# A change to a kernel

A Trainium2 kernel in Tile. Each change is traced through the code before it is run; then its result is given, and at the end why.

## The inputs

From the reference program:

~~~python
D_MODEL = 1024
BATCH = 1
SEQ = 256
DEPTH = 2
D_MIX = D_MODEL
GLA_HEADS = 4
GLA_DK = 64
GLA_DV = 128
GLA_QK = GLA_HEADS * GLA_DK
GLA_WIDTH = GLA_HEADS * GLA_DV
GLA_LOWRANK = 16
GLA_TAU = 16.0
GLA_CHUNK = 64
SSD_HEADS = 8
SSD_HEADDIM = 64
SSD_WIDTH = SSD_HEADS * SSD_HEADDIM
SSD_GROUPS = 2
SSD_STATE = 64
SSD_BC = SSD_GROUPS * SSD_STATE
SSD_CONV = 4
SSD_CONV_DIM = SSD_WIDTH + 2 * SSD_BC
SSD_CHUNK = 128
D_FF = 3584
N_EXPERTS = 8
TOP_K = 2
EPS = 1e-6
IN_SIZES = (GLA_QK, GLA_QK, GLA_WIDTH, GLA_WIDTH, GLA_LOWRANK,
            SSD_WIDTH, SSD_WIDTH, SSD_BC, SSD_BC, SSD_HEADS)
IN_SPLITS = [int(s) for s in np.cumsum(IN_SIZES)[:-1]]
D_IN_PROJ = int(sum(IN_SIZES))
kernel_name = "hybrid_gla_ssd_adaln_moe_trunk"
~~~

The reference program's inputs, by name, type and shape:

~~~text
x: float32 [1, 256, 1024]
c: float32 [1, 1024]
ada_w: float32 [2, 1024, 6144]
ada_b: float32 [2, 6144]
norm1_w: float32 [2, 1024]
w_in: float32 [2, 1024, 2840]
gla_a_w: float32 [2, 16, 256]
gla_a_b: float32 [2, 256]
gla_norm_w: float32 [2, 128]
conv_w: float32 [2, 4, 768]
conv_b: float32 [2, 768]
dt_bias: float32 [2, 8]
a_log: float32 [2, 8]
d_skip: float32 [2, 8]
ssd_norm_w: float32 [2, 512]
w_out: float32 [2, 1024, 1024]
norm2_w: float32 [2, 1024]
ffn_w_gate: float32 [1, 1024, 3584]
ffn_w_up: float32 [1, 1024, 3584]
ffn_w_down: float32 [1, 3584, 1024]
router_w: float32 [1, 1024, 8]
moe_w_gate: float32 [1, 8, 1024, 3584]
moe_w_up: float32 [1, 8, 1024, 3584]
moe_w_down: float32 [1, 8, 3584, 1024]
final_norm_w: float32 [1024]
~~~

## The kernel

This version passes the check below. Parts that the changes do not touch are left out, as marked.

~~~python
from collections import deque
from contextlib import ExitStack
import concourse.bass as bass
import concourse.tile as tile
from concourse import mybir
from concourse._compat import with_exitstack
F = mybir.dt.float32
R = mybir.dt.float32r
BF = mybir.dt.bfloat16
I32 = mybir.dt.int32
U32 = mybir.dt.uint32
AF = mybir.ActivationFunctionType
OP = mybir.AluOpType
AX = mybir.AxisListType
P = 128
D = 1024
DK = D // P
NL = 2
# ... lines 19 to 21 left out
NE = 8
EPS = 1e-6
# ... lines 24 to 28 left out
def trunk(ctx: ExitStack, tc: tile.TileContext, a: dict, out: bass.AP):
    nc = tc.nc
    pe, dve, act, pool, sp = nc.tensor, nc.vector, nc.scalar, nc.gpsimd, nc.sync
    const = ctx.enter_context(tc.tile_pool(name="const", bufs=1))
    wpool = ctx.enter_context(tc.tile_pool(name="wpool", bufs=NH))
    main = ctx.enter_context(tc.tile_pool(name="main", bufs=1))
    psum = ctx.enter_context(tc.tile_pool(name="psum", bufs=1, space=bass.MemoryType.PSUM))
    ctx.enter_context(tc.manual_schedule())
    uid = [0]
    def nm(s):
        uid[0] += 1
        return f"{s}_{uid[0]}"
    def ps_mm():
        return psum.tile([P, 512], F, name=nm("mm"), tag="mm", bufs=3)
    def ps_t():
        return psum.tile([P, 512], F, name=nm("pt"), tag="t", bufs=1)
    def ps_y():
        return psum.tile([P, 2, 512], F, name=nm("y"), tag="y", bufs=2)
    def halves_of(t):
        return slice(t * P, (t + 1) * P)
    plan = []
    state = {"dma": 0, "next": 0, "part": None, "out": 0, "hold": False}
    raws, ready, later = {}, deque(), deque()
    def w_item(view, shape):
        plan.append(("w", view, shape))
    def ada_item(l, j, i):
        plan.append(("ada", (l, j, i), [2, D]))
    def pump():
        n = sum(1 for i in raws if i >= state["next"])
        while n < RAW and state["dma"] < len(plan):
            i = state["dma"]
            kind, what, shape = plan[i]
# ... lines 61 to 63 left out
            if kind == "ada":
                l, j, k = what
                view = a["ada_w"][l, k * 256:(k + 1) * 256, j * D:(j + 1) * D].rearrange("(k p) n -> p k n", p=P)
            elif kind == "adah":
                l, j, hf, k = what
                c0 = j * D + hf * 512
                view = a["ada_w"][l, k * 512:(k + 1) * 512, c0:c0 + 512].rearrange("(k p) n -> p k n", p=P)
# ... lines 71 to 76 stand in the diff
    def split_half(r, shape, i):
        n = shape[0] // 2
        src = r[:, i * n:(i + 1) * n]
        h = wpool.tile([P, n] + shape[1:], R, name=nm("wh"), tag="wh", bufs=NH)
        act.activation(h, src, AF.Copy)
        lo = wpool.tile([P, n] + shape[1:], R, name=nm("wl"), tag="wl", bufs=NH)
        dve.tensor_tensor(lo, src, h.bitcast(F), op=OP.subtract)
        return i * n, n, h, lo
    def fill(limit=99):
        while limit and state["out"] < NH and state["next"] < len(plan):
            i = state["next"]
            kind, what, shape = plan[i]
            if kind == "bar":
                return
            r = raws[i]
            if kind == "w":
                if state["part"] is None:
                    ready.append(split_half(r, shape, 0))
                    state["part"] = 1
                    state["out"] += 1
                    limit -= 1
                    continue
                ready.append(split_half(r, shape, 1))
                state["part"] = None
                state["out"] += 1
                limit -= 1
            elif kind == "ada":
                ada_sum(*what, r)
            else:
                ada_half_sum(*what, r)
            state["next"] += 1
            del raws[i]
            pump()
    def pass_bar():
        assert plan[state["next"]][0] == "bar"
        state["next"] += 1
        pump()
        fill()
    def w_next():
        return ready.popleft()
    def w_done(n=1):
# ... lines 118 to 120 left out
        if not state["hold"]:
            fill()
    first = main.tile([P, 512], F, name="first", tag="rt", bufs=2)
    prow, brow, c_rows, jp = first[:102, 0:P], first[:96, P:256], first[:DK, 256:384], first[:, 384:512].bitcast(I32)
    sp.dma_start(c_rows, a["c"].rearrange("b (k p) -> (b k) p", p=P))
    x = main.tile([P, 2, D], F, name="x")
    for t in range(2):
        act.dma_start(x[:, t, :], a["x"][0, t * P:(t + 1) * P, :])
    pool.iota(jp, pattern=[[1, P]], base=0, channel_multiplier=-1)
    ident = const.tile([P, P], F, name="ident")
    dve.tensor_scalar(ident, jp, 0.0, None, op0=OP.is_equal)
    mhalf = const.tile([P, 8], F, name="mhalf")
    pool.memset(mhalf, -0.5)
# ... lines 134 to 140 stand in the diff
        sp.dma_start(brow, a["ada_b"].rearrange("l (s p) -> (l s) p", p=P))
        r0 = 0
        for name, n in (("norm1_w", 16), ("norm2_w", 16), ("gla_norm_w", 2), ("ssd_norm_w", 8), ("conv_b", 12)):
            sp.dma_start(prow[r0:r0 + n, :], a[name].rearrange("l (k p) -> (l k) p", p=P))
            r0 += n
        sp.dma_start(prow[r0:r0 + 48, :], a["conv_w"].rearrange("l w (k p) -> (l w k) p", p=P))
    for l in range(NL):
        pool.dma_start(sw[:, l, :, 0:16], a["w_in"][l, :, 1536:1552].rearrange("(k p) n -> p k n", p=P))
        pool.dma_start(sw[:, l, :, 16:24], a["w_in"][l, :, 2832:2840].rearrange("(k p) n -> p k n", p=P))
# ... lines 150 to 156 stand in the diff
    pcol = const.tile([P, 102], F, name="pcol")
    bcol = const.tile([P, 2, 6, DK], F, name="bcol")
    mods = const.tile([P, NL, 6, DK], F, name="mods")
    msum = const.tile([P, NL, 6, DK], F, name="msum")
    pt = ps_t()
    pe.transpose(pt[:, :DK], c_rows, ident[:DK, :DK])
    act.activation(s_col, pt[:, :DK], AF.Silu)
    tri = const.tile([P, P], F, name="tri")
    dve.tensor_scalar(tri, jp, 0.0, None, op0=OP.is_ge)
    strib = const.tile([P, P], BF, name="strib")
    dve.tensor_scalar(strib, jp, 0.0, None, op0=OP.is_gt)
    btri = const.tile([P, P], F, name="btri")
# ... lines 169 to 171 left out
    onesb = const.tile([P, P], BF, name="onesb")
    pool.memset(onesb, 1.0)
    iota_s = const.tile([P, P], F, name="iota_s")
# ... lines 175 to 178 left out
    def make_cols():
        p = ps_t()
        pe.transpose(p[:, :102], prow, ident[:102, :102])
        pe.transpose(p[:, 128:224], brow, ident[:96, :96])
        dve.tensor_copy(pcol, p[:, :102])
        dve.tensor_copy(bcol.rearrange("p l j k -> p (l j k)"), p[:, 128:224])
    wide = {}
    def mult_add(acc, w, k):
        if k == 0:
            dve.tensor_scalar(acc, w, s_col[:, k:k + 1], None, op0=OP.mult)
        else:
            dve.scalar_tensor_tensor(acc, w, s_col[:, k:k + 1], acc, op0=OP.mult, op1=OP.add)
    def ada_cols(l, j, hf):
        ks = slice(4 * hf, 4 * hf + 4)
        p = ps_t()
        for k in range(4):
            pe.transpose(p[:, k * P:(k + 1) * P], wide[l, j][:, hf, k * P:(k + 1) * P], ident)
        junk = main.tile([P, 512], F, name=nm("rt"), tag="rt", bufs=2)
        for k in range(4):
            act.activation(junk[:, k * P:(k + 1) * P], p[:, k * P:(k + 1) * P], AF.Copy,
# ... lines 199 to 208 stand in the diff
                later.popleft()()
            wide[l, j] = main.tile([P, 2, 512], F, name=nm("acc"), tag="adaacc", bufs=1)
        acc = wide[l, j].rearrange("p h n -> p (h n)")
        for kk in range(2):
            mult_add(acc, r[:, kk], 2 * i + kk)
        if i == 3:
            later.append(lambda: None)
            later.append(lambda: ada_cols(l, j, 0))
            later.append(lambda: ada_cols(l, j, 1))
    def mm3(ps, xh, xl, wh, wl, start, stop):
        pe.matmul(ps, xh, wh, start=start, stop=False)
        pe.matmul(ps, xl, wh, start=False, stop=False)
        pe.matmul(ps, xh, wl, start=False, stop=stop)
    def row_bcast(col):
        row = main.tile([P, D], F, name=nm("row"), tag="row", bufs=1)
        for hf in range(2):
            p = ps_mm()
            for k in range(4):
                kk = hf * 4 + k
                pe.matmul(p[:, k * P:(k + 1) * P], col[:, kk:kk + 1].to_broadcast([P, P]), ident,
                          start=True, stop=True)
            act.activation(row[:, hf * 512:(hf + 1) * 512], p, AF.Copy)
        return row
    def rstd(ss, n, width):
        r = main.tile([P, n], F, name=nm("rs"), tag="rs", bufs=4)
# ... lines 234 to 261 stand in the diff
                dve.tensor_scalar(tmp[:, k], src[:, k], scale[k], None, op0=OP.mult)
            else:
                act.activation(dst_h[:, k], src[:, k], AF.Identity, scale=scale[k], bias=shift[k])
                dve.tensor_scalar(tmp[:, k], src[:, k], scale[k], shift[k], op0=OP.mult, op1=OP.add)
        dve.tensor_tensor(dst_l, tmp, dst_h.bitcast(F), op=OP.subtract)
    def new_hT():
        h = main.tile([P, DK, 256], R, name=nm("hTh"), tag="hTh")
        lo = main.tile([P, DK, 256], R, name=nm("hTl"), tag="hTl")
        return h, lo
    def norm_cols(l, base, jsc, hf):
        am = main.tile([P, 4], F, name=nm("amh"), tag="amh", bufs=2)
        b0 = base + l * 8 + 4 * hf
# ... lines 274 to 293 stand in the diff
    def last_parts(k0s):
        parts = []
        for k0 in k0s:
            for _ in range(2):
# ... lines 298 to 338 stand in the diff
    cst = const.tile([P, NE], F, name="cst")
    def router_consts():
        dve.scalar_tensor_tensor(am, mods[:, 1, 4], 1.0, pcol[:, 24:32], op0=OP.add, op1=OP.mult)
        dve.tensor_tensor(rwa, rw, am[:, :, None].to_broadcast([P, DK, NE]), op=OP.mult)
        p = ps_t()
        for k in range(DK):
            pe.matmul(p[:, :NE], mods[:, 1, 3, k:k + 1].to_broadcast([P, P]), rw[:, k], start=k == 0, stop=k == 7)
        dve.tensor_copy(cst, p[:, :NE])
    def wview(l, c0, c1, k0, k1):
        return a["w_in"][l, k0 * P:k1 * P, c0:c1].rearrange("(k p) n -> p k n", p=P)
    def tok_part(ps, hT, t, part, base=0):
        k0, n, wh, wl = part
        for k in range(n):
            kk = base + k0 + k
            mm3(ps, hT[0][:, kk, halves_of(t)], hT[1][:, kk, halves_of(t)], wh[:, k], wl[:, k], kk == 0, kk == 7)
    def col_part(pss, hT, part, base=0):
        k0, n, wh, wl = part
        for ct, ps in enumerate(pss):
            cs = slice(ct * P, (ct + 1) * P)
            for k in range(n):
                kk = base + k0 + k
                mm3(ps, wh[:, k, cs], wl[:, k, cs], hT[0][:, kk], hT[1][:, kk], kk == 0, kk == 7)
    def first_t0(pss, held):
        def go(hT):
            pss.extend([ps_mm(), ps_mm()])
            for _ in range(2):
                part = w_next()
                held.append(part)
                tok_part(pss[0], hT, 0, part, 0)
        return go
    def first_rest(pss, held, hT):
        for part in held:
            tok_part(pss[1], hT, 1, part, 0)
            w_done()
        for _ in range(2):
            part = w_next()
            for t in range(2):
                tok_part(pss[t], hT, t, part, 4)
            w_done()
    def mixer(l, mp, hT, pz, held):
        swh = mp.tile([P, DK, 24], R, name=nm("swh"), tag="swh")
        swl = mp.tile([P, DK, 24], R, name=nm("swl"), tag="swl")
        def small_split():
            act.activation(swh, sw[:, l], AF.Copy)
            dve.tensor_tensor(swl, sw[:, l], swh.bitcast(F), op=OP.subtract)
        def q_parts(n, base):
            for _ in range(n):
# ... lines 386 to 404 stand in the diff
                    for t in range(2):
# ... lines 406 to 411 stand in the diff
            small_split()
        else:
            small_split()
# ... lines 415 to 434 stand in the diff
        pool.memset(qep, 0.0)
        xin = mp.tile([P, 6, 259], F, name=nm("xin"), tag="xm", bufs=1)
        pool.memset(xin[:, :, 0:3], 0.0)
        att = []
        for t in range(2):
            z_t = mp.tile([P, 4, P], F, name=nm("attm"), tag=f"attm{t}")
            pool.memset(z_t, 0.0)
            att.append(z_t)
# ... lines 443 to 445 left out
        for c in range(3):
            z_t = mp.tile([P, 4, P], F, name=nm("spad"), tag=f"spad{c}")
            pool.memset(z_t, 0.0)
            s_pad.append(z_t)
        s_ssd = mp.tile([P, 512], F, name=nm("sssd"), tag="sssd")
        pool.memset(s_ssd, 0.0)
# ... lines 452 to 459 stand in the diff
            pe.matmul(pl[:, t * 256:(t + 1) * 256], alrT[:, halves_of(t)], gaw[:, l], start=True, stop=True)
        la = mp.tile([P, 2, 256], F, name=nm("la"), tag="a2", bufs=4)
        lf = la.rearrange("p t d -> p (t d)")
        dta = mp.tile([P, 2, 8], F, name=nm("dta"), tag="dta")
        act.activation(dta, dtt, AF.Abs)
        act.activation(dta, dta, AF.Exp, scale=-1.0)
        act.activation(dta, dta, AF.Ln, bias=ones[:, 0:1])
        act.activation(lf, pl, AF.Abs)
        act.activation(lf, lf, AF.Exp, scale=-1.0)
        act.activation(lf, lf, AF.Ln, bias=ones[:, 0:1])
        dve.scalar_tensor_tensor(dtt, dtt, 0.0, dta, op0=OP.max, op1=OP.add)
        dve.tensor_tensor(dta, dtt, negA[:, l][:, None, :].to_broadcast([P, 2, 8]), op=OP.mult)
        dve.scalar_tensor_tensor(lf, pl, 0.0, lf, op0=OP.min, op1=OP.subtract)
        q_parts(2 if l else 1, 4)
        qkT = mp.tile([P, 4, 256], F, name=nm("qkT"), tag="q4", bufs=2)
        for j in range(2):
            act.activation(qkT[:, 2 * j:2 * j + 2], pq[j][:, :, :256], AF.Copy)
        px = [ps_y(), ps_y()]
        def x_part(base):
            col_part([px[ct // 2][:, ct % 2, :256] for ct in range(4)], hT, w_next(), base)
            w_done()
        x_part(0)
        pb = ps_mm()
        pbv = pb.rearrange("p (d t) -> p d t", d=2)
        for dt_ in range(2):
            for t in range(2):
                pe.matmul(pbv[:, dt_, halves_of(t)], la[:, t, halves_of(dt_)], btri, start=True, stop=True)
        pcum = ps_t()
# ... lines 488 to 495 left out
        act.activation(enb, pbv, AF.Exp, scale=-1.0)
# ... lines 497 to 506 left out
        for dt_ in range(2):
            for c in range(3):
                cs = slice(c * 64, (c + 1) * 64)
# ... lines 510 to 549 left out
        pv = [ps_mm(), ps_mm()]
        ees = []
        def v_part(ps, base):
            part = w_next()
# ... lines 554 to 585 left out
        mg = mp.tile([P, 2, D], F, name=nm("mg"), tag="xm", bufs=1)
# ... lines 587 to 596 left out
        def contrib(c, p):
# ... lines 598 to 600 left out
            for dt_ in range(2):
                for b in range(2):
                    ps_ = slice(b * 64, (b + 1) * 64)
                    src = p[ps_, dt_ * 256 + b * P:dt_ * 256 + (b + 1) * P]
# ... lines 605 to 619 left out
            junk = main.tile([P, 4, P], F, name=nm("rt"), tag="rt", bufs=2)
# ... lines 621 to 639 left out
        for t in range(2):
            gm = mp.tile([P, 2, P], F, name=nm("gm"), tag="gm", bufs=1)
# ... lines 642 to 666 left out
        def ssd_norm(t):
            yt = yts[t]
            dve.tensor_tensor(yt, yt, sz[:, t], op=OP.mult)
            ss = mp.tile([P, 1], F, name=nm("yss"), tag="yss", bufs=2)
            act.activation(mg[:, t, 512:1024], yt, AF.Square, accum_out=ss)
            r = rstd(ss, 1, 512.0)
            dve.tensor_scalar(mg[:, t, 512:1024], yt, r, None, op0=OP.mult)
        pst = ps_t()
        pe.matmul(pst, btok, xdl, start=True, stop=True)
        for g in range(2):
            ps_ = slice(g * 64, (g + 1) * 64)
            act.activation(s_ssd[ps_, g * 256:(g + 1) * 256], pst[ps_, g * 256:(g + 1) * 256], AF.Copy)
# ... lines 679 to 681 left out
        pyi = ps_mm()
        pe.matmul(pyi, xc[:, 5, halves_of(1)], s_ssd, start=True, stop=True)
        yi = mp.tile([P, 512], F, name=nm("yi"), tag="a2", bufs=4)
        dve.tensor_tensor(yi.rearrange(h8, h=8), pyi.rearrange(h8, h=8),
                          ecum[:, 1, :, None].to_broadcast([P, 8, 64]), op=OP.mult)
        dve.tensor_tensor(yts[1], yts[1], yi, op=OP.add)
# ... lines 688 to 690 left out
        sg = mp.tile([P, 2, 512], F, name=nm("sg"), tag="sg")
        for t in range(2):
            act.activation(sg[:, t], pg[t], AF.Silu)
        gla_out(1, ps_mm())
        mT = new_hT()
# ... lines 696 to 702 stand in the diff
            dve.tensor_tensor(mg[:, t, 0:512], mg[:, t, 0:512], sg[:, t], op=OP.mult)
        g1 = row_bcast(mods[:, l, 2])
        py = [ps_y(), ps_y()]
        for i in range(4):
            k, n, wh, wl = w_next()
            for t in range(2):
                down_part(py, t, mT, (4 + 2 * (i // 2) + k, wh, wl), i == 0, False)
# ... lines 710 to 712 left out
        return py, g1, mT
    def glu(fp, hT, nt, ys, c0=0, at=None, tail=False, first=None):
        pend = None
        none = lambda c, pos: None
        at = at or none
        def product(c):
            pss = [ps_mm() for _ in range(nt)]
            for i in range(4):
                k0, n, wh, wl = w_next()
                for t in range(nt):
                    tok_part(pss[t], hT, t, (k0, n, wh, wl), 4 * (i // 2))
                w_done()
            return pss
        def transp(hs, ths, t):
            p = ps_t()
            for k in range(4):
                pe.transpose(p[:, k * P:(k + 1) * P], hs[t][:, k * P:(k + 1) * P], ident)
            pv = p.rearrange("p (k t) -> p k t", k=4)
# ... lines 731 to 736 left out
        def down(c, ths):
            for i in range(4):
                k, n, wh, wl = w_next()
# ... lines 740 to 771 left out
        for hf in range(2):
            for _ in range(2):
                k0, n, wh, wl = w_next()
# ... lines 775 to 797 left out
    def moe(mo, ys, row, mT):
        l = 1
        acc = mo.tile([P, 2, D], F, name="acc")
        fnw = mo.tile([P, D], F, name="fnw")
        pool.dma_start(fnw, dram(a["final_norm_w"], 0, [[0, P], [1, D]]))
        xnh = mo.tile([P, 2, D], R, name="xnh")
        xnl = mo.tile([P, 2, D], R, name="xnl")
        lgT = mo.tile([NE, 256], F, name="lgT")
        lg = mo.tile([P, 2, 8], F, name="lg")
        mx = mo.tile([P, 2, 8], F, name="mx")
        ix = mo.tile([P, 2, 8], U32, name="ix")
        ixf = mo.tile([P, 2, 8], F, name="ixf")
        oh = mo.tile([P, 2, 2, 8], F, name="oh")
        pr = mo.tile([P, 2, 2], F, name="pr")
        m = mo.tile([P, 2, 8], F, name="m")
        mb = mo.tile([P, 2, 8], BF, name="mb")
        gates = mo.tile([P, 2, 8], F, name="gates")
        pos = mo.tile([P, 2, 8], F, name="pos")
        cnt = mo.tile([P, 8], F, name="cnt")
# ... lines 817 to 849 stand in the diff
            pe.transpose(p[:, t * 8:(t + 1) * 8], lgT[:, halves_of(t)], ident[:NE, :NE])
        for t, r in enumerate((r0, r1)):
            dve.scalar_tensor_tensor(lg[:, t], p[:, t * 8:(t + 1) * 8], r, cst, op0=OP.mult, op1=OP.add)
        for t in range(2):
            dve.max(mx[:, t], lg[:, t])
# ... lines 855 to 857 left out
        for t in range(2):
            dve.tensor_tensor(oh[:, t], iota_s[:, None, :8].to_broadcast([P, 2, 8]),
                              ixf[:, t, 0:2, None].to_broadcast([P, 2, 8]), op=OP.is_equal)
        dve.tensor_tensor(mb, oh[:, :, 0], oh[:, :, 1], op=OP.add)
        pp = ps_mm()
        pe.matmul(pp[:, 0:8], strib, mb[:, 0], start=True, stop=True)
        pe.matmul(pp[:, 8:16], strib, mb[:, 1], start=True, stop=False)
        pe.matmul(pp[:, 8:16], onesb, mb[:, 0], start=False, stop=True)
# ... lines 866 to 872 stand in the diff
            dve.tensor_reduce(cmx, cnt, axis=AX.X, op=OP.max)
            dve.tensor_scalar(cmi, cmx, float(-P), 0.0, op0=OP.add, op1=OP.max)
            for t in range(2):
                dve.tensor_tensor(pr[:, t, 1:2], mx[:, t, 1:2], mx[:, t, 0:1], op=OP.subtract)
            act.activation(pr[:, :, 1:2], pr[:, :, 1:2], AF.Exp)
            dve.tensor_scalar(pr[:, :, 0:1], pr[:, :, 1:2], 1.0, None, op0=OP.add)
            dve.reciprocal(pr[:, :, 0:1], pr[:, :, 0:1])
            dve.tensor_tensor(pr[:, :, 1:2], pr[:, :, 1:2], pr[:, :, 0:1], op=OP.mult)
            for t in range(2):
                dve.tensor_scalar(gates[:, t], oh[:, t, 0], pr[:, t, 0:1], None, op0=OP.mult)
                dve.scalar_tensor_tensor(gates[:, t], oh[:, t, 1], pr[:, t, 1:2], gates[:, t], op0=OP.mult, op1=OP.add)
        xgh = main.tile([P, 2, DK, P], R, name="xgh", tag="hTh")
        xgl = main.tile([P, 2, DK, P], R, name="xgl", tag="hTl")
        def slots(e, base):
            pm = mo.tile([P, 2, P], R, name=nm("pm"), tag="pm", bufs=2)
            if base:
                sl = mo.tile([P, 2], F, name=nm("sl"), tag="sl", bufs=2)
                dve.tensor_scalar(sl, pos[:, :, e], float(-base), None, op0=OP.add)
# ... lines 891 to 894 left out
        def gather(e, pm, hf):
            p = ps_mm()
            for k in range(4):
                kk = hf * 4 + k
                for i, src in enumerate((xnh, xnl)):
# ... lines 900 to 902 left out
            ks = slice(4 * hf, 4 * hf + 4)
# ... lines 904 to 906 left out
        def slots_T(pm):
            pT = mo.tile([P, 2, P], R, name=nm("pT"), tag="pT", bufs=2)
            p = ps_t()
            for t in range(2):
                pe.transpose(p[:, t * P:(t + 1) * P], pm[:, t].bitcast(F), ident)
            dve.tensor_copy(pT, p[:, :256].rearrange("p (t s) -> p t s", t=2))
            return pT
        def y_split(y, hf, row=None):
            yh = mo.tile([P, 512], R, name=nm("yh"), tag="yh", bufs=2)
            yl = mo.tile([P, 512], R, name=nm("yl"), tag="yl", bufs=2)
            src = y[:, hf]
            if row is not None:
                src = main.tile([P, 512], F, name=nm("rt"), tag="rt", bufs=2)
                dve.tensor_tensor(src, y[:, hf], row[:, hf * 512:(hf + 1) * 512], op=OP.mult)
            act.activation(yh, src, AF.Copy)
            dve.tensor_tensor(yl, src, yh.bitcast(F), op=OP.subtract)
            return yh, yl
        def combine(e, pT, yhl, hf, first, dst):
            hs = slice(hf * 512, (hf + 1) * 512)
            for t in range(2):
                p = ps_mm()
# ... lines 928 to 930 left out
                if first:
                    dve.tensor_scalar(dst[:, t, hs], p, g, None, op0=OP.mult)
                else:
                    dve.scalar_tensor_tensor(dst[:, t, hs], p, g, dst[:, t, hs], op0=OP.mult, op1=OP.add)
        def combine_x(e, pT, y):
            for hf in range(2):
                combine(e, pT, y_split(y, hf, g2), hf, False, x)
# ... lines 938 to 950 stand in the diff
            for hf in range(2):
# ... lines 952 to 961 stand in the diff
        pT = slots_T(pm)
        state["hold"] = False
        fill()
        g2 = None
        prev = None
        for e in range(NE):
            y = ps_y()
            nxt = {}
            def at(c, where):
# ... lines 971 to 973 left out
                if e == 0 and (c, where) == (1, "g"):
                    g2 = row_bcast(mods[:, l, 5])
                if prev is not None:
# ... lines 977 to 980 left out
                    if (c, where) == (0, "u"):
                        combine(pe_, ppT, nxt["y0"], 0, pe_ == 0, acc)
                    if (c, where) == (1, "g"):
                        combine(pe_, ppT, nxt["y1"], 1, pe_ == 0, acc)
                if e + 1 < NE:
# ... lines 986 to 993 left out
                elif (c, where) in ((2, "g"), (3, "g")):
                    t = c - 2
                    for hf in range(2):
                        hs = slice(hf * 512, (hf + 1) * 512)
                        dve.tensor_tensor(acc[:, t, hs], acc[:, t, hs], g2[:, hs], op=OP.mult)
                        dve.tensor_tensor(x[:, t, hs], x[:, t, hs], acc[:, t, hs], op=OP.add)
            glu(mo, (xgh[:, e % 2], xgl[:, e % 2]), 1, [y], at=at)
# ... lines 1001 to 1003 left out
        finish()
        wg, wu, wd = a["moe_w_gate"][0], a["moe_w_up"][0], a["moe_w_down"][0]
        over = nc.values_load(cmi[0:1, 0:1], min_val=0, max_val=P)
        with tc.If(over > 0):
            for e in range(NE):
# ... lines 1009 to 1012 left out
                y = ps_y()
                first_item = len(plan)
# ... lines 1015 to 1017 left out
                fill()
                glu(mo, (xgh[:, e % 2], xgl[:, e % 2]), 1, [y])
                combine_x(e, pT, y)
            finish()
    ada_rest = deque((l, j, i) for l in range(NL) for j in range(6) for i in range(4) if l or j > 1)
    def ada_next():
        if ada_rest:
            ada_item(*ada_rest.popleft())
# ... lines 1026 to 1036 stand in the diff
                for i in range(2):
                    w_item(wview(l, c0, c1, 4 * i, 4 * i + 4), [4, 512])
        if l == 0:
            ada_next()
        for i in range(2):
# ... lines 1042 to 1052 left out
        for k0 in (4, 6, 0, 2):
            w_item(a["w_out"][l, k0 * P:(k0 + 2) * P, :].rearrange("(k p) n -> p k n", p=P), [2, D])
            if l == 0 and k0 >= 4:
                ada_next()
                if k0 == 6:
# ... lines 1058 to 1065 left out
        if cnt_[0] % 3 != 2:
            ada_next()
    glu_items(a["ffn_w_gate"][0], a["ffn_w_up"][0], a["ffn_w_down"][0], 2, each)
    assert not ada_rest, len(ada_rest)
    mixer_items(1)
# ... lines 1071 to 1077 stand in the diff
        py, g1, mT = mixer(0, mp, None, [], [])
    with tc.tile_pool(name="ffn", bufs=1) as fp:
        pss, held = [], []
        hT = handoff(py, g1, mT, (0, 2), (0, 16, 4, 3), first_t0(pss, held))
        ys = [ps_y(), ps_y()]
        g2 = [None]
        def at(c, where):
            if (c, where) == (6, "g"):
                g2[0] = row_bcast(mods[:, 0, 5])
        ths = glu(fp, hT, 2, ys, first=(pss, held), at=at)
        while later:
            later.popleft()()
        pz, held = [], []
        hT = handoff(ys, g2[0], ths, (0, 2), (1, 0, 1, 0), first_t0(pz, held))
    with tc.tile_pool(name="mix1", bufs=1) as mp:
        py, g1, mT = mixer(1, mp, hT, pz, held)
    with tc.tile_pool(name="moe", bufs=1) as mo:
        moe(mo, py, g1, mT)
_INS = ["x", "c", "ada_w", "ada_b", "norm1_w", "w_in", "gla_a_w", "gla_a_b", "gla_norm_w", "conv_w", "conv_b",
# ... lines 1097 to 1113 left out
~~~

## The check

Each version is built for the chip and then run in the instruction-level simulator with its race detector on. The run must end, and the outputs must be finite and agree with the reference within bounds. A version can fail by a data race, a semaphore race, a deadlock, NaN or inf, wrong values, a read of memory that it has not written, or a refusal by the build. The simulator fills memory that was never written with NaN and refuses most reads of bytes that still belong to an earlier tile. Tile gives a tile its slot at its first write; tiles of one tag take their slots in the order in which the code first writes them, while other ready work may be reordered; a deadlock over slots is found when the kernel is built.

## Change 1, to the kernel above

~~~diff
--- before.py
+++ after.py
@@ -71,6 +71,8 @@
             else:
                 view = what
             r = wpool.tile([P] + shape, F, name=nm("raw"), tag="raw", bufs=RAW)
+            if i == 2:
+                small_loads()
             sp.dma_start(r, view)
             raws[i] = r
             n += 1
@@ -134,7 +136,8 @@
     ones = const.tile([P, 1], F, name="ones")
     pool.memset(ones, 1.0)
     dtb = const.tile([P, 3, NL, 8], F, name="dtb")
-    gaw = const.tile([17, NL, 256], F, name="gaw")
+    gaw = const.tile([25, NL, 256], F, name="gaw")
+    pool.memset(gaw, 0.0)
     rw = const.tile([P, DK, NE], F, name="rw")
     sw = const.tile([P, NL, DK, 24], F, name="sw")
     def small_loads():
@@ -150,7 +153,7 @@
     for i, name in enumerate(("dt_bias", "a_log", "d_skip")):
         pool.dma_start(dtb[:, i], dram(a[name], 0, [[0, P], [8, NL], [1, 8]]))
     pool.dma_start(gaw[0:16], a["gla_a_w"].rearrange("l r d -> r l d"))
-    pool.dma_start(gaw[16:17], a["gla_a_b"].rearrange("l (o d) -> o l d", o=1))
+    pool.dma_start(gaw[24:25], a["gla_a_b"].rearrange("l (o d) -> o l d", o=1))
     pool.dma_start(rw, a["router_w"][0].rearrange("(k p) e -> p k e", p=P))
     s_col = const.tile([P, DK], F, name="s_col")
     negA = const.tile([P, NL, 8], F, name="negA")
@@ -199,10 +202,31 @@
                            accum_out=msum[:, l, j, 4 * hf + k:4 * hf + k + 1])
         dve.tensor_tensor(mods[:, l, j, ks], msum[:, l, j, ks], bcol[:, l, j, ks], op=OP.add)
     def ada_half_sum(l, j, hf, i, r):
-        if (hf, i) == (0, 0):
-            wide[l, j] = main.tile([P, 2, 512], F, name=nm("acch"), tag=("adaacc", "row")[j], bufs=1)
-        for kk in range(4):
-            mult_add(wide[l, j][:, hf], r[:, kk], 4 * i + kk)
+        if j:
+            if i == 0:
+                wide[l, j, hf] = ps_y()
+            acc = wide[l, j, hf][:1, 0]
+            for kk in range(4):
+                k = 4 * i + kk
+                pe.matmul(acc, s_col[:, k:k + 1], r[:, kk], start=k == 0, stop=k == 7)
+        else:
+            if (hf, i) == (0, 0):
+                wide[l, j] = main.tile([P, 2, 512], F, name=nm("acch"), tag="adaacc", bufs=1)
+            for kk in range(4):
+                mult_add(wide[l, j][:, hf], r[:, kk], 4 * i + kk)
+    def ada_half_cols(l, hf):
+        ks = slice(4 * hf, 4 * hf + 4)
+        p = wide[l, 1, hf]
+        row = main.tile([P, 512], F, name=nm("rt"), tag="rt", bufs=2)
+        act.activation(row[0:1], p[0:1, 0], AF.Copy)
+        for k in range(4):
+            cs = slice(k * P, (k + 1) * P)
+            pe.matmul(p[:, 1, k:k + 1], row[0:1, cs], ones[0:1], start=True, stop=True)
+        for k in range(4):
+            cs = slice(k * P, (k + 1) * P)
+            pe.matmul(p[:, 1, 4 + k:5 + k], wide[l, 0][:, hf, cs], ones, start=True, stop=True)
+        for j in range(2):
+            dve.tensor_tensor(mods[:, l, 1 - j, ks], p[:, 1, 4 * j:4 * j + 4], bcol[:, l, 1 - j, ks], op=OP.add)
     def ada_sum(l, j, i, r):
         if i == 0:
             while later:
@@ -234,28 +258,29 @@
         dve.tensor_scalar(r, ss, 1.0 / width, EPS, op0=OP.mult, op1=OP.add)
         pool.tensor_tensor(r, r, mhalf[:, 0:n], op=OP.pow)
         return r
-    def rms_scale(t):
-        xn = main.tile([P, D], F, name=nm("xn"), tag="xn", bufs=2)
+    def row_stats(t):
+        work = main.tile([P, 640], F, name=nm("xn"), tag="xn", bufs=2)
         ss = main.tile([P, 2], F, name=nm("ss"), tag="ss", bufs=2)
-        for hf in range(2):
-            hs = slice(hf * 512, (hf + 1) * 512)
-            act.activation(xn[:, hs], x[:, t, hs], AF.Square, accum_out=ss[:, hf:hf + 1])
-        r = main.tile([P, 1], F, name=nm("rs"), tag="rs", bufs=4)
-        dve.tensor_scalar(r, ss[:, 0:1], 1.0 / D, EPS, op0=OP.mult, op1=OP.add)
-        dve.scalar_tensor_tensor(r, ss[:, 1:2], 1.0 / D, r, op0=OP.mult, op1=OP.add)
-        pool.tensor_tensor(r, r, mhalf[:, 0:1], op=OP.pow)
-        return xn, r
-    def normalise(t, xn, r):
-        dve.tensor_scalar(xn, x[:, t], r, None, op0=OP.mult)
-    def residual(y, row, t):
-        for hf in range(2):
-            hs = slice(hf * 512, (hf + 1) * 512)
-            tmp = main.tile([P, 512], F, name=nm("rt"), tag="rt", bufs=2)
-            dve.tensor_tensor(tmp, y[:, hf], row[:, hs], op=OP.mult)
-            dve.tensor_tensor(x[:, t, hs], x[:, t, hs], tmp, op=OP.add)
+        def sq(hf):
+            act.activation(work[:, P:], x[:, t, hf * 512:(hf + 1) * 512], AF.Square, accum_out=ss[:, hf:hf + 1])
+        def finish():
+            r = main.tile([P, 1], F, name=nm("rs"), tag="rs", bufs=4)
+            dve.tensor_scalar(r, ss[:, 0:1], 1.0 / D, EPS, op0=OP.mult, op1=OP.add)
+            dve.scalar_tensor_tensor(r, ss[:, 1:2], 1.0 / D, r, op0=OP.mult, op1=OP.add)
+            pool.tensor_tensor(r, r, mhalf[:, 0:1], op=OP.pow)
+            return r
+        def diag(r):
+            dve.tensor_scalar(work[:, :P], ident, r, None, op0=OP.mult)
+            return work[:, :P]
+        return sq, finish, diag
+    def residual(y, row, t, hf):
+        hs = slice(hf * 512, (hf + 1) * 512)
+        tmp = main.tile([P, 512], F, name=nm("rt"), tag="rt", bufs=2)
+        dve.tensor_tensor(tmp, y[:, hf], row[:, hs], op=OP.mult)
+        dve.tensor_tensor(x[:, t, hs], x[:, t, hs], tmp, op=OP.add)
     def split_cols(dst_h, dst_l, src, scale, shift=None):
         n = len(scale)
-        tmp = main.tile([P, n, P], F, name=nm("sct"), tag="rt", bufs=2)
+        tmp = main.tile([P, n, src.shape[-1]], F, name=nm("sct"), tag="rt", bufs=2)
         for k in range(n):
             if shift is None:
                 act.activation(dst_h[:, k], src[:, k], AF.Copy, scale=scale[k])
@@ -274,20 +299,24 @@
         dve.scalar_tensor_tensor(am, mods[:, l, jsc, 4 * hf:4 * hf + 4], 1.0, pcol[:, b0:b0 + 4],
                                  op0=OP.add, op1=OP.mult)
         return am
-    def transpose4(src, hf, ps=ps_mm):
-        p = ps()
+    def transpose4(src, hf, p):
         for k in range(4):
             kk = 4 * hf + k
             pe.transpose(p[:, k * P:(k + 1) * P], src[:, kk * P:(kk + 1) * P], ident)
+        return p.rearrange("p (k t) -> p k t", k=4)
+    def norm_T(t, hf, dg, p):
+        for k in range(4):
+            kk = 4 * hf + k
+            pe.matmul(p[:, k * P:(k + 1) * P], x[:, t, kk * P:(kk + 1) * P], dg, start=True, stop=True)
         return p.rearrange("p (k t) -> p k t", k=4)
     def norm_split(pv, hT, t, hf, am, sh):
         ts_ = halves_of(t)
         ks = slice(4 * hf, 4 * hf + 4)
         split_cols(hT[0][:, ks, ts_], hT[1][:, ks, ts_], pv, [am[:, k:k + 1] for k in range(4)],
                    [sh[:, 4 * hf + k:4 * hf + k + 1] for k in range(4)])
-    def down_part(ys, t, xT, part, first, last):
+    def down_part(ys, t, xT, part, first, last, hfs=(0, 1)):
         k, wh, wl = part
-        for hf in range(2):
+        for hf in hfs:
             hs = slice(hf * 512, (hf + 1) * 512)
             mm3(ys[t][:, hf], xT[0][:, k, halves_of(t)], xT[1][:, k, halves_of(t)], wh[:, 0, hs], wl[:, 0, hs],
                 first, last)
@@ -298,41 +327,46 @@
                 k, n, wh, wl = w_next()
                 parts.append((k0 + k, wh, wl))
         return parts
-    def t0_pass(ys, xT, parts):
-        for hf in range(2):
-            hs = slice(hf * 512, (hf + 1) * 512)
-            for i, (k, wh, wl) in enumerate(parts):
-                mm3(ys[0][:, hf], xT[0][:, k, :P], xT[1][:, k, :P], wh[:, 0, hs], wl[:, 0, hs],
-                    False, i == len(parts) - 1)
     def handoff(ys, row, xT, k0s, norm, t0_work):
         l, base, jsc, jsh = norm
-        parts = last_parts(k0s)
         ams = [norm_cols(l, base, jsc, hf) for hf in range(2)]
         sh = mods[:, l, jsh]
+        parts = last_parts(k0s)
         state["hold"] = True
-        t0_pass(ys, xT, parts)
-        residual(ys[0], row, 0)
-        xn0, r0 = rms_scale(0)
-        normalise(0, xn0, r0)
-        hT = []
+        sq0, fin0, diag0 = row_stats(0)
+        sq1, fin1, diag1 = row_stats(1)
+        for hf in range(2):
+            for i, part in enumerate(parts):
+                down_part(ys, 0, xT, part, False, i == 3, (hf,))
+            residual(ys[0], row, 0, hf)
+            sq0(hf)
+        dg0 = diag0(fin0())
         for i, part in enumerate(parts):
-            if i == 3:
-                pv = [transpose4(xn0, hf) for hf in range(2)]
-            down_part(ys, 1, xT, part, False, i == 3)
+            down_part(ys, 1, xT, part, False, i == 3, (0,))
+        residual(ys[1], row, 1, 0)
+        sq1(0)
+        for i, part in enumerate(parts):
+            down_part(ys, 1, xT, part, False, i == 3, (1,))
             w_done()
-            if i < 2:
-                fill(1)
+            if i == 0:
+                pv = [norm_T(0, 0, dg0, ps_t())]
+            if i == 1:
+                pv.append(norm_T(0, 1, dg0, ps_mm()))
         hT = new_hT()
         norm_split(pv[0], hT, 0, 0, ams[0], sh)
-        residual(ys[1], row, 1)
-        xn1, r1 = rms_scale(1)
+        fill(1)
         norm_split(pv[1], hT, 0, 1, ams[1], sh)
-        normalise(1, xn1, r1)
+        residual(ys[1], row, 1, 1)
+        sq1(1)
+        r1 = fin1()
+        fill(1)
+        dg1 = diag1(r1)
         state["hold"] = False
+        t0_work(hT)
         fill()
-        t0_work(hT)
+        p = ps_y()
         for hf in range(2):
-            norm_split(transpose4(xn1, hf), hT, 1, hf, ams[hf], sh)
+            norm_split(norm_T(1, hf, dg1, p[:, hf]), hT, 1, hf, ams[hf], sh)
         return hT
     am = const.tile([P, DK], F, name="am")
     rwa = const.tile([P, DK, NE], F, name="rwa")
@@ -386,19 +420,30 @@
                 col_part([pq[ct // 2][:, ct % 2, :256] for ct in range(4)], hT, w_next(), base)
                 w_done()
         if l == 0:
-            xns = [rms_scale(t) for t in range(2)]
+            dgs = []
             for t in range(2):
-                normalise(t, *xns[t])
+                sq, fin, diag = row_stats(t)
+                sq(0)
+                sq(1)
+                dgs.append(diag(fin()))
             hT = new_hT()
             for i in range(2):
+                pv = []
+                for ps in (ps_mm, ps_t):
+                    p = ps().rearrange("p (k t) -> p k t", k=2)
+                    for k in range(2):
+                        kk = 4 * i + 2 * len(pv) + k
+                        for t in range(2):
+                            pe.matmul(p[:, k, halves_of(t)], x[:, t, kk * P:(kk + 1) * P], dgs[t], start=True, stop=True)
+                    pv.append(p)
+                ada_half_cols(0, i)
+                am = norm_cols(0, 0, 1, i)
                 for j in range(2):
-                    ada_cols(0, j, i)
-                am = norm_cols(0, 0, 1, i)
-                for t in range(2):
-                    norm_split(transpose4(xns[t][0], i, ps_t if i else ps_mm), hT, t, i, am, mods[:, 0, 0])
+                    k0 = 4 * i + 2 * j
+                    split_cols(hT[0][:, k0:k0 + 2], hT[1][:, k0:k0 + 2], pv[j], [am[:, 2 * j + k:2 * j + k + 1] for k in range(2)],
+                               [mods[:, 0, 0, k0 + k:k0 + k + 1] for k in range(2)])
                 if i == 0:
                     pz.extend([ps_mm(), ps_mm()])
-                    pq = [ps_y(), ps_y()]
                 pass_bar()
                 for _ in range(2):
                     part = w_next()
@@ -406,6 +451,7 @@
                         tok_part(pz[t], hT, t, part, 4 * i)
                     w_done()
                 if i == 0:
+                    pq = [ps_y(), ps_y()]
                     q_parts(2, 0)
             act.activation(negA, dtb[:, 1], AF.Exp)
             dve.tensor_scalar(negA, negA, -1.0, None, op0=OP.mult)
@@ -415,20 +461,14 @@
             first_rest(pz, held, hT)
             pq = [ps_y(), ps_y()]
         psw = ps_t()
-        for t in range(2):
-            for k in range(DK):
-                mm3(psw[:, t * 32:t * 32 + 24], hT[0][:, k, halves_of(t)], hT[1][:, k, halves_of(t)],
-                    swh[:, k], swl[:, k], k == 0, k == 7)
-        pswv = psw[:, :64].rearrange("p (t n) -> p t n", t=2)
-        alr = mp.tile([P, 2, 16], F, name=nm("alr"), tag="alr")
-        dve.tensor_copy(alr, pswv[:, :, 0:16])
-        dtt = mp.tile([P, 2, 8], F, name=nm("dtt"), tag="dtt")
-        dve.tensor_tensor(dtt, pswv[:, :, 16:24], dtb[:, 0, l][:, None, :].to_broadcast([P, 2, 8]), op=OP.add)
+        for k in range(DK):
+            mm3(psw[:24, :256], swh[:, k], swl[:, k], hT[0][:, k], hT[1][:, k], k == 0, k == 7)
+        alrT = mp.tile([25, 256], F, name=nm("alrT"), tag="gm", bufs=1)
+        pool.memset(alrT, 1.0)
+        dve.tensor_copy(alrT[0:24, :], psw[:24, :256])
         sz = mp.tile([P, 2, 512], F, name=nm("sz"), tag="sz")
         for t in range(2):
             act.activation(sz[:, t], pz[t], AF.Silu)
-        alrT = mp.tile([17, 256], F, name=nm("alrT"), tag="gm", bufs=1)
-        pool.memset(alrT, 1.0)
         kep = mp.tile([P, 4, 256], F, name=nm("kep"), tag="q4", bufs=2)
         pool.memset(kep, 0.0)
         qep = mp.tile([P, 2, 3, P], F, name=nm("qep"), tag="qep")
@@ -452,8 +492,10 @@
         q_parts(1 if l else 0, 0)
         p = ps_mm()
         for t in range(2):
-            pe.transpose(p[:16, t * P:(t + 1) * P], alr[:, t], ident)
-        dve.tensor_copy(alrT[0:16, :], p[0:16, :256])
+            pe.transpose(p[:, t * 32:t * 32 + 24], alrT[0:24, halves_of(t)], ident[:24, :24])
+        dtt = mp.tile([P, 2, 8], F, name=nm("dtt"), tag="dtt")
+        dve.tensor_tensor(dtt, p[:, :64].rearrange("p (t n) -> p t n", t=2)[:, :, 16:24],
+                          dtb[:, 0, l][:, None, :].to_broadcast([P, 2, 8]), op=OP.add)
         q_parts(1, 0 if l else 4)
         pl = ps_t()
         for t in range(2):
@@ -696,7 +738,7 @@
         def merged_T(t, k0):
             ts_ = halves_of(t)
             cols = [pc(34, l, 4, k) if k0 else pc(32, l, 1, 0) for k in range(4)]
-            split_cols(mT[0][:, k0:k0 + 4, ts_], mT[1][:, k0:k0 + 4, ts_], transpose4(mg[:, t], k0 // 4), cols)
+            split_cols(mT[0][:, k0:k0 + 4, ts_], mT[1][:, k0:k0 + 4, ts_], transpose4(mg[:, t], k0 // 4, ps_mm()), cols)
         for t in range(2):
             merged_T(t, 4)
         for t in range(2):
@@ -817,33 +859,48 @@
         cmx = mo.tile([P, 1], F, name="cmx")
         cmi = mo.tile([P, 1], I32, name="cmi")
         shc = mods[:, l, 3]
+        xT = mo.tile([P, DK, 256], F, name="xT", tag="xT")
+        plg = []
+        def logits(t):
+            for kk in range(DK):
+                pe.matmul(plg[0][:NE, halves_of(t)], rwa[:, kk], xT[:, kk, halves_of(t)], start=kk == 0, stop=kk == 7)
         parts = last_parts((0, 2))
         state["hold"] = True
-        t0_pass(ys, mT, parts)
-        residual(ys[0], row, 0)
-        xn0, r0 = rms_scale(0)
-        xT = mo.tile([P, DK, 256], F, name="xT")
+        sq0, fin0, _ = row_stats(0)
+        sq1, fin1, _ = row_stats(1)
+        for hf in range(2):
+            for i, part in enumerate(parts):
+                down_part(ys, 0, mT, part, False, i == 3, (hf,))
+            residual(ys[0], row, 0, hf)
+            sq0(hf)
+        r0 = fin0()
         for i, part in enumerate(parts):
-            if i == 2:
-                pv = [transpose4(x[:, 0], hf) for hf in range(2)]
-            down_part(ys, 1, mT, part, False, i == 3)
+            down_part(ys, 1, mT, part, False, i == 3, (0,))
+        residual(ys[1], row, 1, 0)
+        sq1(0)
+        act.activation(xnh[:, 0], x[:, 0], AF.Copy, scale=r0)
+        for i, part in enumerate(parts):
+            down_part(ys, 1, mT, part, False, i == 3, (1,))
             w_done()
             if i < 2:
-                fill(1)
-        act.activation(xT[:, 0:4, 0:P], pv[0], AF.Copy)
-        act.activation(xT[:, 4:8, 0:P], pv[1], AF.Copy)
-        residual(ys[1], row, 1)
-        xn1, r1 = rms_scale(1)
-        pv = [transpose4(x[:, 1], hf) for hf in range(2)]
-        act.activation(xT[:, 0:4, P:256], pv[0], AF.Copy)
-        dve.tensor_copy(xT[:, 4:8, P:256], pv[1])
-        plg = ps_t()
-        for kk in range(DK):
-            pe.matmul(plg[:NE, :256], rwa[:, kk], xT[:, kk], start=kk == 0, stop=kk == 7)
-        for t, (xn, r) in enumerate(((xn0, r0), (xn1, r1))):
-            normalise(t, xn, r)
-            act.activation(xnh[:, t], xn, AF.Copy)
-        dve.tensor_tensor(xnl[:, 0], xn0, xnh[:, 0].bitcast(F), op=OP.subtract)
+                pv = transpose4(x[:, 0], i, (ps_t if i else ps_mm)())
+                act.activation(xT[:, 4 * i:4 * i + 4, 0:P], pv, AF.Copy)
+        residual(ys[1], row, 1, 1)
+        sq1(1)
+        dve.scalar_tensor_tensor(xnl[:, 0], x[:, 0], r0, xnh[:, 0].bitcast(F), op0=OP.mult, op1=OP.subtract)
+        r1 = fin1()
+        plg.append(ps_mm())
+        logits(0)
+        p = ps_y()
+        for hf in range(2):
+            pv = transpose4(x[:, 1], hf, p[:, hf])
+            if hf:
+                dve.tensor_copy(xT[:, 4:8, P:256], pv)
+            else:
+                act.activation(xT[:, 0:4, P:256], pv, AF.Copy)
+        logits(1)
+        plg = plg[0]
+        act.activation(xnh[:, 1], x[:, 1], AF.Copy, scale=r1)
         dve.tensor_copy(lgT, plg[:NE, :256])
         p = ps_mm()
         for t in range(2):
@@ -866,7 +923,7 @@
         pe.matmul(pp[:, 16:24], onesb, mb[:, 0], start=True, stop=False)
         pe.matmul(pp[:, 16:24], onesb, mb[:, 1], start=False, stop=True)
         dve.tensor_tensor(m, oh[:, :, 0], oh[:, :, 1], op=OP.add)
-        dve.tensor_tensor(xnl[:, 1], xn1, xnh[:, 1].bitcast(F), op=OP.subtract)
+        dve.scalar_tensor_tensor(xnl[:, 1], x[:, 1], r1, xnh[:, 1].bitcast(F), op0=OP.mult, op1=OP.subtract)
         dve.tensor_copy(pos, pp[:, 0:16].rearrange("p (t e) -> p t e", t=2))
         def make_gates():
             dve.tensor_copy(cnt, pp[:, 16:24])
@@ -938,13 +995,13 @@
         def finish():
             ss = mo.tile([P, 2, 2], F, name=nm("fss"), tag="fss")
             r = mo.tile([P, 2], F, name=nm("fr"), tag="fr")
-            xf = [main.tile([P, D], F, name=nm("xf"), tag="xn", bufs=2) for _ in range(2)]
+            xf = mo.tile([P, 2, D], F, name=nm("xf"), tag="xT")
             for hf in range(2):
                 hs = slice(hf * 512, (hf + 1) * 512)
                 for t in range(2):
                     junk = main.tile([P, 512], F, name=nm("rt"), tag="rt", bufs=2)
                     act.activation(junk, x[:, t, hs], AF.Square, accum_out=ss[:, t, hf:hf + 1])
-                    dve.tensor_tensor(xf[t][:, hs], x[:, t, hs], fnw[:, hs], op=OP.mult)
+                    dve.tensor_tensor(xf[:, t, hs], x[:, t, hs], fnw[:, hs], op=OP.mult)
             dve.tensor_tensor(r, ss[:, :, 0], ss[:, :, 1], op=OP.add)
             dve.tensor_scalar(r, r, 1.0 / D, EPS, op0=OP.mult, op1=OP.add)
             pool.tensor_tensor(r, r, mhalf[:, 0:2], op=OP.pow)
@@ -952,10 +1009,10 @@
                 for t in range(2):
                     hs = slice(hf * 512, (hf + 1) * 512)
                     if t:
-                        act.activation(xf[t][:, hs], xf[t][:, hs], AF.Copy, scale=r[:, t:t + 1])
+                        act.activation(xf[:, t, hs], xf[:, t, hs], AF.Copy, scale=r[:, t:t + 1])
                     else:
-                        dve.tensor_scalar(xf[t][:, hs], xf[t][:, hs], r[:, t:t + 1], None, op0=OP.mult)
-                    sp.dma_start(out[0, t * P:(t + 1) * P, hs], xf[t][:, hs])
+                        dve.tensor_scalar(xf[:, t, hs], xf[:, t, hs], r[:, t:t + 1], None, op0=OP.mult)
+                    sp.dma_start(out[0, t * P:(t + 1) * P, hs], xf[:, t, hs])
         pm = slots(0, 0)
         for hf in range(2):
             gather(0, pm, hf)
@@ -1026,11 +1083,18 @@
     def mixer_items(l):
         if l == 0:
             for hf in range(2):
-                for j in range(2):
+                if hf == 0:
                     for i in range(2):
-                        plan.append(("adah", (0, j, hf, i), [4, 512]))
+                        for j in (1, 0):
+                            plan.append(("adah", (0, j, hf, i), [4, 512]))
                 plan.append(("bar", None, None))
+                if hf == 0:
+                    for i in range(2):
+                        plan.append(("adah", (0, 1, 1, i), [4, 512]))
                 w_item(wview(l, 1552, 2064, 4 * hf, 4 * hf + 4), [4, 512])
+                if hf == 0:
+                    for i in range(2):
+                        plan.append(("adah", (0, 0, 1, i), [4, 512]))
                 w_item(wview(l, 0, 512, 4 * hf, 4 * hf + 4), [4, 512])
         else:
             for c0, c1 in ((1552, 2064), (0, 512)):
@@ -1071,7 +1135,6 @@
     for e in range(NE):
         glu_items(a["moe_w_gate"][0, e], a["moe_w_up"][0, e], a["moe_w_down"][0, e], 1)
     pump()
-    small_loads()
     fill()
     make_cols()
     with tc.tile_pool(name="mix0", bufs=1) as mp:
~~~

### Trace

1. The hunks, in the diff's order.
 - `pump`: `small_loads()` is called at plan index 2.
 - `gaw` grows to 25 rows with a memset; the bias row moves from 16 to 24.
 - `ada_half_sum`: j=1 accumulates on PE into a `ps_y()` tile; j=0 stays in `adaacc`. `ada_half_cols` is new (tags `rt` and `y`).
 - `rms_scale`/`normalise` become `row_stats` (tag `xn`, 640 wide); `residual` goes by half; `split_cols` takes its width from `src`.
 - `transpose4` takes its PSUM tile; `norm_T` is new; `down_part` gains `hfs`.
 - `handoff` is reordered and ends with a `ps_y()`.
 - Mixer 0's opening: `pv` from `mm` and `t`, `ada_half_cols`, `pq` allocated later.
 - Small projection: `psw[:24,:256]`, `alrT` [25,256], `dtt` from transposes.
 - `merged_T` passes `ps_mm()`.
 - `moe`: logits by half, `xnl` from x directly; `finish` uses tag `xT`.
 - `mixer_items(0)`: new plan order. The tail drops its own `small_loads()`.

2. `small_loads` inside `pump`: is it defined, and does it run before `make_cols`? The closure is defined ahead of the first `pump()` near the end of the function. Index 2 is `("adah", (0, 1, 0, 1))`. It precedes the bar, so it is reached by the first `pump()` or by the pumps inside the first `fill()`. `make_cols()` follows. Closed.

3. `gaw`: `pool.memset(gaw, 0.0)` writes 25 rows, then DMAs write 0:16 and 24:25. `alrT` is memset to 1.0 and its rows 0:24 are overwritten, so row 24 stays 1 and rows 16..23 (dt) meet zero weights. The product is unchanged. `psw[:24,:256]` has stationary [128,24] and moving [128,256], a legal shape. The transposes fill columns 0:24 and 32:56 of `p`; `dtt` reads 16:24 and 48:56, all written. Closed.

4. Arithmetic of `ada_half_sum`, j=1: `acc` is [1,512], one bank; k runs 0..3 for i=0 and 4..7 for i=1, with start at 0 and stop at 7. `ada_half_cols` copies that row to SBUF. It then forms four [128,1] columns from `row[0:1, cs]` times `ones[0:1]`, and four from `wide[l, 0][:, hf, cs]` times `ones`, a sum over partitions. Columns 0:4 go to `mods` 1 and 4:8 to `mods` 0, since `1 - j` is 1 then 0. Each matmul in bank 1 is its own start/stop group, so a start that clears the bank's bits harms no open sum (the Trainium skill's PSUM page says that only the bits are cleared). Values are right.

5. Who holds the `y` slots? The pool line is `tag="y", bufs=2`, each tile two banks. `mm` takes 3 banks and `t` takes 1, so all 8 banks are in use and no third `y` slot exists. The new plan for layer 0 is:
 - 0..3: adah (1,hf0,i0), (0,hf0,i0), (1,hf0,i1), (0,hf0,i1); 4: bar
 - 5, 6: adah (1,hf1,i0), (1,hf1,i1); 7: w z0; 8, 9: adah (0,hf1,i0), (0,hf1,i1); 10: w q0
 - 11: bar; 12: w z1; 13: w q1.

6. Trace of first writes to `y`.
 - The first `fill()` runs items 0..3 and stops at the bar. `wide[0,1,0]` is y#1, slot A.
 - Mixer, i=0: `ada_half_cols(0, 0)` makes the last reads of y#1, so A becomes free.
 - `pass_bar()` then calls `fill()`. Item 5 executes `wide[l, j, hf] = ps_y()` and its matmuls: y#2, slot B. Could this come later? Item 7 (z0) stands behind it, and the next lines call `w_next()` for z0, so items 5 and 6 must already have been issued.
 - z0 goes to `pz`. Then `pq = [ps_y(), ps_y()]` and `q_parts(2, 0)`.
 - `col_part` writes `pq[0][:,0]`, `pq[0][:,1]`, `pq[1][:,0]`, `pq[1][:,1]`. `pq[0]` is y#3 and takes A. `pq[1]` is y#4 and needs B.

7. Question: is y#2 finished by then? Its only readers are in `ada_half_cols(0, 1)`: `act.activation(row[0:1], p[0:1, 0], AF.Copy)`, and the `dve.tensor_tensor` over `p[:, 1, ...]` behind new PE writes to the same tile. That call stands in the loop trip i=1, after `q_parts(2, 0)` of trip i=0. `pq[0]` cannot give A back either, since `pq` is still accumulated at base 4 and read by `act.activation(qkT...` later. Three `y` tiles are live over two slots.

8. Does moving `pq` below the `tok_part` loop help? A slot is taken at the first write, and that write was in `q_parts` anyway, so the move changes nothing about when B is needed.

9. Could the work of trip i=1 run ahead and free B? Its inputs do not depend on `pq[1]`: items 8 and 9 stand before q0, a third `mm` slot and the `t` slot are free, and `rt` slots rotate. So a scheduler free to lift later PE work over the blocked write would escape. The kernel however enters `tc.manual_schedule()`, which by its name keeps each engine's order as written. PE then meets the first matmul into `pq[1]`, which waits for the release of y#2, while that release needs PE's `p[:, 1, k:k+1]` matmuls queued behind it. That is a cycle. How far manual scheduling binds the order is the one uncertain point.

10. The base shows no such demand: it kept its j=1 accumulator in SBUF under tag `row`, so `y` held only `pq` here. The third tile comes from this change.

11. `mm` and `t` in the same loop: at i=0 `pv` takes one `mm` and `t`, freed by `split_cols`; `pz` then holds two `mm`; at i=1 `pv` needs one `mm` and `t`. Fits.

12. `handoff`: `ps_y()` after `t0_work` needs a slot; `residual(ys[0], row, 0, 1)` and `residual(ys[1], row, 1, 1)` have made the last reads of both `ys`. `pv` holds `t` and one `mm`, both read by `norm_split` before `first_t0` writes two `mm`. The two `fill(1)` calls give the two halves that `first_t0` pops. Closed.

13. `norm_T` gives x transposed times diag(r), equal to the old normalise then transpose. In `sq`, the second half overwrites only `work[:, P:]`; `diag` writes the first 128 columns. Closed.

14. `moe`: `plg` takes one `mm`; `transpose4` for t=0 took `mm` and `t`, and t=1 uses `ps_y()` after both residuals. `logits(1)` restarts the bank only after the t=0 group has finished, on other columns. `xnl` = x·r − xnh keeps the old meaning. `xf` takes `xT`'s slot after `xT`'s last read. Closed.

15. Weighing: the only fault found is the `y` tag, with `wide[0,1,1]`, `pq[0]` and `pq[1]` live together over `bufs=2`. It does not depend on timing if PE keeps the written order, and it would be met when the build assigns slots, before any value is compared. The forecast is a deadlock over slots, with the remaining doubt on reordering.

Verdict before the run: it deadlocks (chance of passing: 27 in 100).

### Result

The version deadlocked.

~~~text
DeadlockException: Deadlock detected!
Tile y_49_302 (needed by I-315, InstMatmult from kernel.py::243) is waiting for a slot of tag 'y' of pool 'psum' (bufs=2); all of that tag's slots are held by y_33_232, y_48_301.
Tile raw_60_395 (needed by I-396, InstDMACopy from kernel.py::76) is waiting for a slot of tag 'raw' of pool 'wpool' (bufs=6); all of that tag's slots are held by raw_34_237, raw_35_243, raw_40_253, raw_41_259, raw_42_265, raw_47_275.
If the tiles on a line above must be live at the same time, raise bufs= for their tag or give some of them another tag.
  line 1173, in kernel: with tile.TileContext(nc) as tc:
~~~

## Trying a fix

Steps 6, 7 and 9 already found this. `y_33_232` is `wide[0, 1, 1]`, `y_48_301` is `pq[0]`, and the waiting `y_49_302` is `pq[1]`, against `bufs=2`. The six held `raw` tiles follow from the stopped queue. The repair to be tried releases the accumulator before `q_parts(2, 0)` and gives the column sums another bank.

~~~diff
--- before.py
+++ after.py
@@ -210,4 +210,8 @@
                 k = 4 * i + kk
                 pe.matmul(acc, s_col[:, k:k + 1], r[:, kk], start=k == 0, stop=k == 7)
+            if i == 1:
+                row = main.tile([P, 512], F, name=nm("rt"), tag="rt", bufs=2)
+                act.activation(row[0:1], acc, AF.Copy)
+                wide[l, j, hf] = row
         else:
             if (hf, i) == (0, 0):
@@ -217,15 +221,14 @@
     def ada_half_cols(l, hf):
         ks = slice(4 * hf, 4 * hf + 4)
-        p = wide[l, 1, hf]
-        row = main.tile([P, 512], F, name=nm("rt"), tag="rt", bufs=2)
-        act.activation(row[0:1], p[0:1, 0], AF.Copy)
+        p = ps_t()
+        row = wide[l, 1, hf]
         for k in range(4):
             cs = slice(k * P, (k + 1) * P)
-            pe.matmul(p[:, 1, k:k + 1], row[0:1, cs], ones[0:1], start=True, stop=True)
+            pe.matmul(p[:, k:k + 1], row[0:1, cs], ones[0:1], start=True, stop=True)
         for k in range(4):
             cs = slice(k * P, (k + 1) * P)
-            pe.matmul(p[:, 1, 4 + k:5 + k], wide[l, 0][:, hf, cs], ones, start=True, stop=True)
+            pe.matmul(p[:, 4 + k:5 + k], wide[l, 0][:, hf, cs], ones, start=True, stop=True)
         for j in range(2):
-            dve.tensor_tensor(mods[:, l, 1 - j, ks], p[:, 1, 4 * j:4 * j + 4], bcol[:, l, 1 - j, ks], op=OP.add)
+            dve.tensor_tensor(mods[:, l, 1 - j, ks], p[:, 4 * j:4 * j + 4], bcol[:, l, 1 - j, ks], op=OP.add)
     def ada_sum(l, j, i, r):
         if i == 0:
@@ -431,4 +434,6 @@
                 pv = []
                 for ps in (ps_mm, ps_t):
+                    if pv:
+                        ada_half_cols(0, i)
                     p = ps().rearrange("p (k t) -> p k t", k=2)
                     for k in range(2):
@@ -437,5 +442,4 @@
                             pe.matmul(p[:, k, halves_of(t)], x[:, t, kk * P:(kk + 1) * P], dgs[t], start=True, stop=True)
                     pv.append(p)
-                ada_half_cols(0, i)
                 am = norm_cols(0, 0, 1, i)
                 for j in range(2):
~~~

Each PE accumulator is copied to an `rt` row as soon as its sum ends, so both `y` slots are free for `pq`. The column sums borrow `t` before the second `pv` tile takes it, and only two `rt` slots are needed: the row is read before `split_cols` rotates them. No tag grows. The remaining risk is a later fault that the deadlock hid, in the rewritten hand-off or expert code. Chance of passing: 81 in 100.

The patched version passed the check.

The passing run confirms that the slot deadlock is gone and that no second fault was behind it in the check; the patched version was not run on a chip. The patch cures the fault. It adds waits, among them these: ScalarE's row copy waits for the PE sum ahead of the z0 splits, and the second `pv` tile waits for the column sums to leave `t`. That the `raw` waits follow from the stopped queue is a likely reading.

## Why change 1 failed

PE kept the written order and met the first write into `pq[1]` before the matmuls of `ada_half_cols(0, 1)`, which the release of `wide[0, 1, 1]` needs. The weight plan fixes when the accumulator is first written, and the loop trip fixes when it is last read; both `pq` tiles open between the two. Before the change the j=1 accumulator lay in SBUF under tag `row`, and `ada_cols` borrowed `ps_t()`, so `y` held only `pq` here.

On a chip. The build stops while the instructions are being ordered, so no program exists and nothing reaches a chip.

The trace in hindsight. The forecast was right. Steps 6 and 7 decided it.

Step 10 holds.

Step 9 rested on a guess, `manual_schedule()` "by its name keeps each engine's order as written"; the result settles that nothing lifted the PE work of trip i=1 over the blocked write. The trace did not foresee the `raw` wait. The patched version bears the account out: it shortens the accumulator's hold on `y` and leaves `bufs=2` and the plan's order as they were.

To carry over. When a tile is moved into a tag that other tiles fill, list every tile of that tag live between its first write and its last access, and compare the count with `bufs`, following the order in which the code issues the writes and reads; here the weight plan fixes part of it.
